# A change to a kernel

A Trainium2 kernel in raw Bass. Each change is traced through the code before it is run; then its result is given, and at the end why.

## The inputs

From the reference program:

~~~python
D_MODEL = 1024
BATCH = 1
SEQ = 1024
DEPTH = 1
N_ATT_HEADS = 4
QK_DIM = 64
V_DIM = 2 * QK_DIM
ATT_QK_WIDTH = N_ATT_HEADS * 2 * QK_DIM
ATT_WIDTH = N_ATT_HEADS * V_DIM
POOL_WINDOWS = (2, 4, 8, 16)
N_POOL_GROUPS = len(POOL_WINDOWS)
POOL_WIDTH = D_MODEL - ATT_WIDTH
POOL_GROUP_DIM = POOL_WIDTH // N_POOL_GROUPS
MIX_WIDTH = ATT_WIDTH + POOL_WIDTH
IN_WIDTH = 2 * ATT_QK_WIDTH + ATT_WIDTH + POOL_WIDTH
N_BUCKETS = 32
MAX_DISTANCE = 128
Q_BLOCK = 128
N_EXPERTS = 32
TOP_K = 4
D_FF = D_MODEL
SWIGLU_LIMIT = 7.0
SWIGLU_ALPHA = 1.702
EXPERT_BLOCK = 128
EPS = 1e-5
kernel_name = "hybrid_diffattn_pool_moe_encoder"
_drawn_inputs = setup_inputs
def setup_inputs(seed: int = 0) -> dict:
    key = jax.random.key(seed)
    ks = jax.random.split(key, 24)
    nrm = lambda k, shape, s: jax.random.normal(k, shape, jnp.float32) * s
    L, D, E, F = DEPTH, D_MODEL, N_EXPERTS, D_FF
    return {
        "x": nrm(ks[0], (BATCH, SEQ, D), 1.0),
        "rel_table": nrm(ks[1], (N_BUCKETS, N_ATT_HEADS), 0.5),
        "norm1": 1.0 + nrm(ks[2], (L, D), 0.05),
        "w_in": nrm(ks[3], (L, D, IN_WIDTH), D ** -0.5),
        "lambda_q1": nrm(ks[4], (L, QK_DIM), 0.1),
        "lambda_k1": nrm(ks[5], (L, QK_DIM), 0.1),
        "lambda_q2": nrm(ks[6], (L, QK_DIM), 0.1),
        "lambda_k2": nrm(ks[7], (L, QK_DIM), 0.1),
        "subln_g": 1.0 + nrm(ks[8], (L, V_DIM), 0.05),
        "w_pool": nrm(ks[9], (L, N_POOL_GROUPS, POOL_GROUP_DIM, POOL_GROUP_DIM), POOL_GROUP_DIM ** -0.5),
        "pool_scale": 1.0 + nrm(ks[10], (L, POOL_WIDTH), 0.1),
        "w_out": nrm(ks[11], (L, MIX_WIDTH, D), MIX_WIDTH ** -0.5),
        "norm2": 1.0 + nrm(ks[12], (L, D), 0.05),
        "w_router": nrm(ks[13], (L, D, E), D ** -0.5),
        "b_router": nrm(ks[14], (L, E), 0.01),
        "w_gate": nrm(ks[15], (L, E, D, F), D ** -0.5),
        "b_gate": nrm(ks[16], (L, E, F), 0.01),
        "w_up": nrm(ks[17], (L, E, D, F), D ** -0.5),
        "b_up": nrm(ks[18], (L, E, F), 0.01),
        "w_down": nrm(ks[19], (L, E, F, D), F ** -0.5),
        "b_down": nrm(ks[20], (L, E, D), 0.01),
        "final_norm": 1.0 + nrm(ks[21], (D,), 0.05),
    }
def setup_inputs(seed=0):
    import zlib
    import numpy as np
    out = dict(_drawn_inputs(seed))
    spreads = {}
    factors = {'b_router': 2.685, 'b_gate': 8.0, 'b_up': 22.55, 'b_down': 8.0}
    for name, (base, spread) in spreads.items():
        noise = np.random.default_rng([zlib.crc32(name.encode()), seed]).standard_normal(out[name].shape)
        drawn = base * np.exp(spread * noise) if base else spread * noise
        out[name] = __import__('jax').numpy.asarray(drawn.astype(out[name].dtype))
    for name, factor in factors.items():
        out[name] = (out[name] * factor).astype(out[name].dtype)
    return out
~~~

## The kernel

This version passes the check below. Parts that the changes do not touch are left out, as marked.

~~~python
import math
from contextlib import ExitStack
import concourse.bass as bass
from concourse import mybir
F32 = mybir.dt.float32
F16 = mybir.dt.float16
BF16 = mybir.dt.bfloat16
I32 = mybir.dt.int32
U32 = mybir.dt.uint32
ALU = mybir.AluOpType
ACT = mybir.ActivationFunctionType
AX_X = mybir.AxisListType.X
P = 128
SEQ = 1024
D = 1024
TT = SEQ // P
DT = D // P
HALF = 512
HEADS = 4
QK = 64
VD = 128
IN_W = 2048
GROUPS = 4
PAD = 8
BUCKETS = 32
BIAS_W = 1920
EXPERTS = 32
TOP_K = 4
CHUNK = 256
MAX_ITEMS = SEQ * TOP_K // CHUNK + EXPERTS
TABLE = MAX_ITEMS + 2
EPS = 1e-5
LAM_INIT = 0.8 - 0.6 * math.exp(-0.3 * 0)
LIMIT = 7.0
ALPHA = 1.702
WIDTHS = (128, 136, 144, 152, 160, 168, 176, 184, 192, 208, 224, 256)
UNITS = HEADS * TT
SETS = 3
def encoder_kernel(nc, t, out):
    with ExitStack() as ctx:
        def sb(name, cols, dt=F32):
            return ctx.enter_context(nc.sbuf_tensor(name, [P, cols], dt))
        def sem(name):
            return ctx.enter_context(nc.semaphore(name))
        def sems(name, n):
            return [sem(f"{name}{i}") for i in range(n)]
        WB = sb("weights", 3 * 8192)
        X = sb("x", 8192)
        Z = sb("work", 19552)
        PS = ctx.enter_context(nc.psum_tensor("psum", [P, 8 * HALF], F32))
        xv = X[:, :].rearrange("p (t d) -> p t d", t=TT)
        def bank(b, n=HALF, at=0):
            return PS[:, b * HALF + at:b * HALF + at + n]
        ident = sb("ident", P)
        gains = sb("gains", 24)
        subg = sb("subg", 1)
        neglam = sb("neglam", 1)
        halfneg = sb("halfneg", 1)
        sumsq = sb("sumsq", TT)
        rstd = sb("rstd", TT)
        meansq = sb("meansq", 2 * TT)
        epsc = sb("epsc", 1)
        rowmax = sb("rowmax", 2 * UNITS)
        negmax = sb("negmax", 2 * UNITS)
        expsum = sb("expsum", 2 * UNITS)
        expinv = sb("expinv", 2 * UNITS)
        mixc = sb("mixc", UNITS)
# ... lines 68 to 74 left out
        hT = WB[:, 16384:24576].rearrange("p (k n) -> p k n", k=DT)
        qT = Z[:, 0:4096].rearrange("p (h n) -> p h n", h=HEADS)
        kT = Z[:, 4096:8192].rearrange("p (h n) -> p h n", h=HEADS)
        vv = Z[:, 8192:12288].rearrange("p (t n) -> p t n", t=TT)
        pT = Z[:, 12288:16448].rearrange("p (g n) -> p g n", g=GROUPS)
        win = Z[:, 16448:18528].rearrange("p (b n) -> p b n", b=2)
        xs = Z[:, 16448:18496].rearrange("p (b n) -> p b n", b=2)
        junk = Z[:, 18528:19552]
        onehot = Z[0:BUCKETS, 8192:10240]
        bvec = Z[0:HEADS, 10240:12288]
        reltab = Z[0:BUCKETS, 4096:4100]
        lamin = Z[:, 0:256].rearrange("p (a b) -> p a b", a=4)
        lamj = Z[:, 256:384].rearrange("p (a b) -> p a b", a=2)
        lamd = Z[:, 384:386]
        lame = Z[:, 386:388]
        grows = Z[0:21, 4224:4352]
        bias = WB[:, 0:HEADS * BIAS_W].rearrange("p (h c) -> p h c", h=HEADS)
        mixT = WB[:, 8192:16384].rearrange("p (c n) -> p c n", c=DT)
        w_out = WB[:, 16384:24576].rearrange("p (c n) -> p c n", c=DT)
        w_pool = Z[:, 18528:19040].rearrange("p (g c) -> p g c", g=GROUPS)
        prob = Z[:, 12288:12288 + SETS * 2048].rearrange("p (s m n) -> p s m n", s=SETS, m=2)
        aT = Z[:, 18528:19552].rearrange("p (k n) -> p k n", k=TT)
        xn = Z[:, 0:2048].rearrange("p (b n) -> p b n", b=2)
        h2T = Z[:, 2048:4096].rearrange("p (b k n) -> p b k n", b=2, k=DT)
        w_r = Z[:, 4096:4352].rearrange("p (k e) -> p k e", k=DT)
        brows = Z[0:EXPERTS, 12288:15360]
        parts = Z[:, 18688:19456].bitcast(BF16)
        parts_e = parts.rearrange("p (e i c) -> p e i c", e=EXPERTS, i=TT)
        parts_i = parts.rearrange("p (e i c) -> p i e c", e=EXPERTS, i=TT)
        pick = Z[:, 6656:7680].rearrange("p (i k e) -> p i k e", i=TT, k=TOP_K)
        gpick = Z[:, 7680:8704].rearrange("p (i k e) -> p i k e", i=TT, k=TOP_K)
        after = Z[:, 8704:8768].bitcast(BF16)
        ones = Z[:, 8768:8832].bitcast(BF16)
        onesf = Z[:, 8832:8960]
        diag = Z[:, 8960:8960 + 3 * TABLE]
        pick0 = Z[:, 16384:17408].bitcast(BF16).rearrange("p (i c) -> p i c", i=TT)
        iota_e = Z[:, 11584:11616]
        iota_p = Z[:, 11616:11617]
        missing = Z[:, 11618:11620]
        b_r = Z[:, 12032:12064]
        gate = Z[:, 12096:12128].rearrange("p (i k) -> p i k", i=TT)
# ... lines 116 to 157 left out
        OUTS = 4
# ... lines 159 to 164 left out
        bvec_d = nc.dram_tensor("bias_rows", [HEADS, 2048], F32)
        brep_d = nc.dram_tensor("bias_rows_repeated", [HEADS, P, 2048], F32)
        xn_d = nc.dram_tensor("normed_rows", [SEQ + CHUNK, D], F32)
        acc_d = nc.dram_tensor("residual_rows", [SEQ + CHUNK, D], F32)
        s_x = sems("x_in", TT)
        s_w = sems("w_in_in", DT)
        s_small = sem("small_in")
# ... lines 172 to 175 left out
        s_bps = sem("bias_psum")
        s_bvec = sem("bias_rows_ready")
        s_bvout = sem("bias_rows_stored")
        s_brep = sem("bias_rows_repeated")
        s_lamin = sem("lambdas_in")
        s_lamd = sem("lambda_dots")
        s_lame = sem("lambda_exps")
        s_lam = sem("lambda_ready")
        s_ss = sem("sumsq_ready")
        s_rstd = sem("rstd_ready")
        s_xs = sem("xs_ready")
        s_xtr = sem("xs_transposed")
        s_hT = sem("hT_ready")
        s_proj = sem("proj_psum")
        s_pa = sem("proj_moved_act")
        s_pd = sem("proj_moved_dve")
        s_pool = sem("pool_ready")
        s_wpool = sem("w_pool_in")
        s_bias = sems("bias_in", HEADS)
        s_wout = sem("w_out_in")
        s_sc = sem("scores_psum")
        s_lg = sem("logits_ready")
        s_nm = sem("negmax_ready")
        s_ex = sem("exp_ready")
        s_a = sem("mixed_probs_ready")
        s_aps = sem("aT_psum")
        s_aT = sem("aT_ready")
        s_o = sem("o_psum")
        s_oc = sem("o_copied")
        s_osq = sem("o_sumsq_ready")
        s_osc = sem("o_scale_ready")
        s_on = sem("o_normed_ready")
        s_ops = sem("oT_psum")
        s_mix = sem("mixT_ready")
        s_y1 = sem("out_proj_psum")
        s_x1 = sem("residual_ready")
        s_ss2 = sem("sumsq2_ready")
# ... lines 213 to 266 left out
        s_pl = sem("pool_step")
        s_act = sem("act_step")
        block = ctx.enter_context(nc.Block())
        N_PROJ = 32
        N_SMALL = 7
        chan_order = [12, 13, 14, 15, 0, 1, 2, 3, 4, 5, 6, 7]
        def proj_out(n):
            half, c = divmod(n, 16)
            cols = slice(half * HALF, (half + 1) * HALF)
            if c < 4:
                return pT[:, c, PAD + half * HALF:PAD + (half + 1) * HALF], 1.0
            if c < 8:
                return qT[:, c - 4, cols], QK ** -0.5
            if c < 12:
                return kT[:, c - 8, cols], 1.0
            return vv[:, half * 4 + c - 12, :], 1.0
        def pool_out(n):
            g, half = divmod(n, 2)
            return mixT[:, 4 + g, half * HALF:(half + 1) * HALF]
        @block.sync
        def _(sp):
            xd = t["x"][0].rearrange("(t p) d -> t p d", p=P)
            wd = t["w_in"][0].rearrange("(k p) n -> k p n", p=P)
            for i in range(4):
                sp.dma_start(xv[:, i, :], xd[i]).then_inc(s_x[i], 16)
            for k in range(DT):
                sp.dma_start(w_in[:, k, :], wd[k]).then_inc(s_w[k], 16)
            for i in range(4, TT):
                sp.dma_start(xv[:, i, :], xd[i]).then_inc(s_x[i], 16)
            sp.wait_ge(s_bvout, 16)
            for h in range(HEADS):
                sp.dma_start(brep_d[h], bvec_d[h:h + 1, :].partition_broadcast(P)).then_inc(s_brep, 16)
            sp.wait_ge(s_brep, 16 * HEADS)
            sp.wait_ge(s_proj, N_PROJ)
            for h in range(HEADS):
                src = bass.AP(brep_d, h * P * 2048 + P - 1, [[2047, P], [1, BIAS_W]])
                sp.dma_start(bias[:, h, :], src).then_inc(s_bias[h], 16)
            sp.dma_start(w_out[:, :, :], t["w_out"][0].rearrange("(c p) n -> p c n", p=P)).then_inc(s_wout, 16)
            sp.wait_ge(s_o, UNITS)
            sp.dma_start(w_r[:, :, :], t["w_router"][0].rearrange("(k p) e -> p k e", p=P)).then_inc(s_small2, 16)
            sp.dma_start(b_r, t["b_router"][0:1, :].partition_broadcast(P)).then_inc(s_small2, 16)
            for n, name in enumerate(("b_gate", "b_up", "b_down")):
                sp.dma_start(brows[:, n * D:(n + 1) * D], t[name][0]).then_inc(s_brow, 16)
            names = ("w_gate", "w_up", "w_down")
            views = [t[name][0].rearrange("e (k p) n -> p e k n", p=P) for name in names]
            sp.wait_ge(s_ops, UNITS)
            sp.dma_start(wex[0][:, :, :], views[0][:, 0, :, :]).then_inc(s_wex[0], 16)
            for i in range(TT + 2):
                sp.wait_ge(s_x1, 2 * min(i, TT - 1) + 2)
                sp.dma_start(acc_d[i * P:(i + 1) * P, :], xv[:, i % TT, :]).then_inc(s_accin, 16)
            for b in range(2):
                sp.wait_ge(s_xnout[b], 16 * TT // 2 + 16)
            sp.wait_ge(s_y1, 2 * TT)
            for m in (1, 2):
                if m == 2:
                    for h in range(2):
                        sp.wait_ge(s_xg[h], 16)
# ... lines 324 to 327 left out
            n_items = sp.value_load(total, min_val=EXPERTS, max_val=MAX_ITEMS)
            with sp.Fori(0, MAX_ITEMS - 1) as j:
                with sp.If(j + 1 < n_items):
                    e = sp.value_load(items[0:1, bass.ds(j + 1, 1)], min_val=0, max_val=EXPERTS - 1)
                    src = [v[:, bass.ds(e, 1), :, :].rearrange("p e k n -> p (e k) n") for v in views]
                    sp.wait_ge(s_gu, 2 * DT * j + DT)
                    sp.dma_start(wex[0][:, :, :], src[0]).then_inc(s_wex[0], 16)
                    sp.wait_ge(s_gu, 2 * DT * j + 2 * DT)
                    sp.dma_start(wex[1][:, :, :], src[1]).then_inc(s_wex[1], 16)
                    sp.wait_ge(s_dps, DT * j + DT)
                    sp.dma_start(wex[2][:, :, :], src[2]).then_inc(s_wex[2], 16)
            sp.wait_ge(s_accin, 16 * (TT + 2))
            sp.wait_ge(s_added, n_items + 1)
            for i in range(TT):
                sp.dma_start(xv[:, i, :], acc_d[i * P:(i + 1) * P, :]).then_inc(s_res[i], 16)
            od = out[0].rearrange("(t p) d -> t p d", p=P)
            for i in range(TT):
# ... lines 345 to 349 left out
        def _(pl):
            step = [0]
            def link(ins):
                step[0] += 1
                ins.then_inc(s_pl, 1)
                pl.wait_ge(s_pl, step[0])
# ... lines 356 to 360 left out
            pl.memset(pT[:, :, 0:PAD], 0.0).then_inc(s_const, 1)
            pl.memset(pT[:, :, PAD + SEQ:], 0.0).then_inc(s_const, 1)
            pl.wait_ge(s_const, 4)
            def rsqrt_mean(dst, src, n, scratch):
                link(pl.tensor_scalar(scratch, src, 1.0 / n, EPS, ALU.mult, ALU.add))
                return pl.tensor_tensor(dst, scratch, halfneg[:, :], ALU.pow)
            for i in range(TT):
                pl.wait_ge(s_ss, i + 1)
                rsqrt_mean(rstd[:, i:i + 1], sumsq[:, i:i + 1], D, meansq[:, i:i + 1]).then_inc(s_rstd, 1)
            pl.wait_ge(s_small, 16 * N_SMALL)
            pl.wait_ge(s_pa, 8 + 2)
            pl.wait_ge(s_pd, 8 + 2)
            for g in range(GROUPS):
                src = pT[:, g, :]
                lo, hi = 1, SEQ + 2 * PAD
                for r in range(g + 1):
                    dst = win[:, r % 2, :]
                    back, ahead = (1, 0) if r == 0 else (1 << (r - 1), 1 << (r - 1))
                    if r:
                        lo, hi = lo + back, hi - ahead
                    link(pl.tensor_tensor(dst[:, lo:hi], src[:, lo - back:hi - back],
                                          src[:, lo + ahead:hi + ahead], ALU.add))
                    src = dst
                mean = win[:, (g + 1) % 2, PAD:PAD + SEQ]
                sums = src[:, PAD:PAD + SEQ]
                tok = pT[:, g, PAD:PAD + SEQ]
                link(pl.tensor_scalar(mean, sums, 1.0 / (2 << g), 0.0, ALU.mult, ALU.add))
                for at, c in ((0, 0), (SEQ - 8, 8)):
                    link(pl.tensor_tensor(mean[:, at:at + 8], sums[:, at:at + 8], edge_v[:, g, c:c + 8], ALU.mult))
                pl.tensor_tensor(tok, mean, tok, ALU.subtract).then_inc(s_pool, 1)
                pl.wait_ge(s_pool, g + 1)
            for u in range(UNITS):
                pl.wait_ge(s_osq, u + 1)
                ms = osq[:, u:u + 1]
                link(pl.tensor_scalar(ms, ms, 1.0 / VD, EPS, ALU.mult, ALU.add))
                link(pl.tensor_tensor(ms, ms, halfneg[:, :], ALU.pow))
                pl.tensor_tensor(oscale[:, u:u + 1], ms, expinv[:, 2 * u:2 * u + 1],
                                 ALU.mult).then_inc(s_osc, 1)
            pl.wait_ge(s_o, UNITS)
            pl.wait_ge(s_aT, UNITS)
            link(pl.memset(ones, 1.0))
            link(pl.memset(after, 1.0))
            pl.affine_select(out=after, in_=after, compare_op=ALU.is_gt, fill=0.0, base=0,
                             pattern=[[1, P]], channel_multiplier=-1).then_inc(s_c2, 1)
            pl.memset(onesf, 1.0).then_inc(s_c2, 1)
            pl.memset(onese, 1.0).then_inc(s_c2, 1)
            exact = dict(allow_small_or_imprecise_dtypes=True)
            pl.iota(iota_e, [[1, EXPERTS]], base=0, channel_multiplier=0, **exact).then_inc(s_c2, 1)
            pl.iota(iota_p, [[1, 1]], base=0, channel_multiplier=1, **exact).then_inc(s_c2, 1)
            pl.iota(iota_c, [[1, CHUNK]], base=0, channel_multiplier=0, **exact).then_inc(s_c2, 1)
            pl.iota(missing, [[P, 2]], base=SEQ + 1, channel_multiplier=1, **exact).then_inc(s_c2, 1)
            pl.iota(parts_e[:, :, :, 0], [[0, EXPERTS], [P, TT]], base=0, channel_multiplier=0, **exact).then_inc(s_tokid, 1)
            pl.iota(parts_e[:, :, :, 1], [[0, EXPERTS], [0, TT]], base=1, channel_multiplier=1, **exact).then_inc(s_tokid, 1)
# ... lines 414 to 417 left out
            def gather_rows(n):
                pl.wait_ge(s_idx, n + 1)
                pl.sem_inc(s_begin, 1)
                for h in range(2):
                    pl.indirect_dma_start(xg[:, h, :], None, xn_d[:, :],
                                          bass.IndirectOffsetOnAxis(idx[:, h:h + 1], 0)).then_inc(s_xg[h], 16)
# ... lines 424 to 433 left out
            for c in (3, 4):
                link(pl.tensor_copy(parts_i[:, :, :, c], rest))
                link(pl.tensor_tensor(rest, rest, parts_i[:, :, :, c], ALU.subtract))
            pl.tensor_copy(parts_i[:, :, :, 5], rest).then_inc(s_parts, 1)
            pl.wait_ge(s_xtp, 4)
# ... lines 439 to 441 left out
            n_items = pl.value_load(total, min_val=EXPERTS, max_val=MAX_ITEMS)
            with pl.Fori(0, MAX_ITEMS) as j:
                with pl.If(j < n_items):
                    gather_rows(j + 2)
                    pl.wait_ge(s_yr, 4 * j + 8)
# ... lines 447 to 456 left out
        def _(act):
# ... lines 458 to 462 left out
            assert len(small) == N_SMALL
            for dst, src in small:
                act.dma_start(dst, src).then_inc(s_small, 16)
            for n, name in enumerate(("lambda_q1", "lambda_k1", "lambda_q2", "lambda_k2")):
                act.dma_start(lamin[:, n, :], t[name].partition_broadcast(P)).then_inc(s_lamin, 16)
            for i in range(TT):
                act.wait_ge(s_x[i], 16)
                if i:
                    act.wait_ge(s_ss, i)
                act.activation(junk, xv[:, i, :], ACT.Square, accum_out=sumsq[:, i:i + 1]).then_inc(s_ss, 1)
                if i == 3:
                    act.wait_ge(s_lamd, 2)
# ... lines 475 to 481 left out
            for n in range(0, N_PROJ, 2):
                act.wait_ge(s_proj, n + 1)
                dst, scale = proj_out(n)
                act.activation(dst, bank(4 + n % 4), ACT.Copy, scale=scale).then_inc(s_pa, 1)
            act.wait_ge(s_ss, TT)
            act.dma_start(w_pool[:, :, :], t["w_pool"][0].rearrange("g c d -> c g d")).then_inc(s_wpool, 16)
            for n in range(0, 2 * GROUPS, 2):
                act.wait_ge(s_proj, N_PROJ + n + 1)
                act.activation(pool_out(n), bank(4 + n % 4), ACT.Copy,
                               scale=gains[:, 16 + n // 2:17 + n // 2]).then_inc(s_pa, 1)
            def exps(u, m):
                c = 2 * u + m
                act.wait_ge(s_nm, c + 1)
                pr = prob[:, u % SETS, m, :]
                act.activation(pr, pr, ACT.Exp, bias=negmax[:, c:c + 1],
                               accum_out=expsum[:, c:c + 1]).then_inc(s_ex, 1)
# ... lines 498 to 528 left out
            for i in range(TT):
# ... lines 530 to 540 left out
                if i < 2:
                    act.dma_start(xn_d[SEQ + i * P:SEQ + (i + 1) * P, :], xn[:, i, :]).then_inc(s_xnout[i], 16)
            act.wait_ge(s_gex, 1)
            act.activation(gate[:, :, :], gate[:, :, :], ACT.Exp).then_inc(s_ge, 1)
# ... lines 545 to 547 left out
            act.sem_inc(s_added, 1)
            with act.Fori(0, MAX_ITEMS) as j:
                with act.If(j < n_items):
                    e = act.value_load(items[0:1, bass.ds(j, 1)], min_val=0, max_val=EXPERTS - 1)
                    act.activation(dcol, ebias_v[:, bass.ds(e, 1), 16:24].rearrange("p e c -> p (e c)"),
# ... lines 553 to 560 left out
                    def move_rows(q):
                        act.wait_ge(s_yps, DT * j + 4 * q + 4)
                        for h in range(2):
                            if q == 0 and h == 0:
                                act.wait_ge(s_added, j + 1)
                                act.wait_ge(s_dest, j + 2)
                            act.activation(yrow[:, h, q * HALF:(q + 1) * HALF], bank(6 - 2 * q + h),
                                           ACT.Copy, scale=dgate[:, h:h + 1]).then_inc(s_yr, 1)
                    for d in range(DT):
# ... lines 570 to 577 left out
            for i in range(TT):
                act.wait_ge(s_res[i], 16)
                if i:
                    act.wait_ge(s_frms, i)
                act.activation(fjunk, xv[:, i, :], ACT.Square, accum_out=fsum[:, i:i + 1]).then_inc(s_fss, 1)
                act.wait_ge(s_fss, i + 1)
                act.activation(frms[:, i:i + 1], fsum[:, i:i + 1], ACT.Sqrt, bias=epsc[:, :],
                               scale=1.0 / D).then_inc(s_frms, 1)
        @block.vector
        def _(dve):
            step = [0]
            def link(ins):
                step[0] += 1
                ins.then_inc(s_dve, 1)
                dve.wait_ge(s_dve, step[0])
# ... lines 593 to 596 left out
            for c in range(4):
                dve.wait_ge(s_bps, c + 1)
                dve.tensor_copy(bvec[:, c * HALF:(c + 1) * HALF], PS[0:HEADS, (1 + c) * HALF:(2 + c) * HALF]).then_inc(s_bvec, 1)
            dve.wait_ge(s_lamin, 64)
            for n in range(2):
# ... lines 602 to 604 left out
            dve.wait_ge(s_lame, 1)
            link(dve.tensor_tensor(neglam[:, :], lame[:, 1:2], lame[:, 0:1], ALU.subtract))
            dve.tensor_scalar(neglam[:, :], neglam[:, :], -LAM_INIT, None, ALU.add).then_inc(s_lam, 1)
            def gain_cols(first, q):
                return gains[:, first + 4 * q:first + 4 * q + 4].unsqueeze(2).to_broadcast([P, 4, P])
            def tok_tile(i):
                dve.wait_ge(s_rstd, i + 1)
                if i >= 2:
                    dve.wait_ge(s_xtr, 2 * i - 2)
                dve.tensor_scalar(xs[:, i % 2, :], xv[:, i, :], rstd[:, i:i + 1], None, ALU.mult).then_inc(s_xs, 1)
                for q in range(2):
                    n = 2 * i + q
                    dve.wait_ge(s_xtr, n + 1)
                    dve.tensor_tensor(hT[:, 4 * q:4 * q + 4, i * P:(i + 1) * P],
                                      bank(n % 4).rearrange("p (k c) -> p k c", k=4), gain_cols(0, q),
                                      ALU.mult).then_inc(s_hT, 1)
            def proj_moves(half):
                for n in range(half * 16 + 1, half * 16 + 16, 2):
                    dve.wait_ge(s_proj, n + 1)
                    dst, scale = proj_out(n)
                    dve.tensor_scalar(dst, bank(4 + n % 4), scale, None, ALU.mult).then_inc(s_pd, 1)
            for i in range(4):
                tok_tile(i)
            dve.wait_ge(s_bvout, 16)
            proj_moves(0)
            for i in range(4, TT):
                tok_tile(i)
            proj_moves(1)
            for n in range(1, 2 * GROUPS, 2):
                dve.wait_ge(s_proj, N_PROJ + n + 1)
                dve.tensor_scalar(pool_out(n), bank(4 + n % 4), gains[:, 16 + n // 2:17 + n // 2], None,
                                  ALU.mult).then_inc(s_pd, 1)
            def logits(u, m):
                h, i = divmod(u, TT)
                c = 2 * u + m
                dve.wait_ge(s_sc, c + 1)
                if u == 0:
                    dve.wait_ge(s_proj, N_PROJ + 2 * GROUPS)
                if i == 0:
                    dve.wait_ge(s_bias[h], 16)
                if u >= SETS:
                    dve.wait_ge(s_aps, u - SETS + 1)
                at = (TT - 1 - i) * P
                dve.tensor_tensor_reduce(out=prob[:, u % SETS, m, :], in0=PS[:, 2 * m * HALF:(2 * m + 2) * HALF],
                                         in1=bias[:, h, at:at + SEQ], scale=1.0, scalar=-3.0e38, op0=ALU.add,
                                         op1=ALU.max, accum_out=rowmax[:, c:c + 1]).then_inc(s_lg, 1)
                dve.wait_ge(s_lg, c + 1)
                dve.tensor_scalar(negmax[:, c:c + 1], rowmax[:, c:c + 1], -1.0, None, ALU.mult).then_inc(s_nm, 1)
            for s in range(UNITS + 4):
# ... lines 654 to 657 left out
                    u = s - 1
                    dve.wait_ge(s_ex, 2 * u + 2)
                    link(dve.reciprocal(expinv[:, 2 * u:2 * u + 2], expsum[:, 2 * u:2 * u + 2]))
                    link(dve.scalar_tensor_tensor(mixc[:, u:u + 1], expsum[:, 2 * u:2 * u + 1], neglam[:, :],
                                                  expinv[:, 2 * u + 1:2 * u + 2], ALU.mult, ALU.mult))
                    pr = prob[:, u % SETS]
                    dve.scalar_tensor_tensor(pr[:, 0, :], pr[:, 1, :], mixc[:, u:u + 1], pr[:, 0, :],
                                             ALU.mult, ALU.add).then_inc(s_a, 1)
                if 0 <= s - 3 < UNITS:
                    u = s - 3
                    dve.wait_ge(s_osc, u + 1)
                    dve.tensor_scalar(obuf[:, u % 3, :], obuf[:, u % 3, :], oscale[:, u:u + 1], None,
                                      ALU.mult).then_inc(s_on, 1)
            def residual(i):
                for q in range(2):
                    n = 2 * i + q
                    dve.wait_ge(s_y1, n + 1)
                    part = xv[:, i, q * HALF:(q + 1) * HALF]
                    dve.tensor_tensor(part, bank(n % 4), part, ALU.add).then_inc(s_x1, 1)
            def router(i):
                for q in range(2):
                    n = 2 * i + q
                    dve.wait_ge(s_xnps, n + 1)
                    if i >= 2:
                        dve.wait_ge(s_rps, i - 1)
                    dve.tensor_tensor(h2T[:, i % 2, 4 * q:4 * q + 4, :],
                                      bank(4 + n % 2).rearrange("p (k c) -> p k c", k=4), gain_cols(8, q),
                                      ALU.mult).then_inc(s_h2, 1)
            def top_k(i):
                dve.wait_ge(s_rps, i + 1)
                dve.tensor_tensor(logit[:, i, :], bank(6 + i % 2, EXPERTS), b_r, ALU.add).then_inc(s_lgt, 1)
                dve.wait_ge(s_lgt, i + 1)
                link(dve.max(top[:, i, :], logit[:, i, :]))
                link(dve.max_index(topi[:, i, :], top[:, i, :], logit[:, i, :]))
                link(dve.tensor_copy(topf[:, i, :], topi[:, i, 0:TOP_K]))
                link(dve.tensor_tensor(pick[:, i, :, :], iota_e.unsqueeze(1).to_broadcast([P, TOP_K, EXPERTS]),
                                       topf[:, i, :].unsqueeze(2).to_broadcast([P, TOP_K, EXPERTS]), ALU.is_equal))
                with nc.allow_low_precision(reason="sums of one 1 at most"):
                    dve.tensor_reduce(mask[:, i, :], pick[:, i, :, :].rearrange("p k e -> p e k"), AX_X,
                                      ALU.add).then_inc(s_mask, 1)
                if i == TT - 1:
                    dve.tensor_tensor(gate[:, :, :], top[:, :, 0:TOP_K], top[:, :, 0:1].to_broadcast([P, TT, TOP_K]),
                                      ALU.subtract).then_inc(s_gex, 1)
            dve.wait_ge(s_small2, 32)
            dve.wait_ge(s_c2, 7)
# ... lines 703 to 718 left out
            def item_slots(e, first_slot):
                return dve.tensor_scalar(col, slot[:, :, e].rearrange("p i e -> p (i e)"), first_slot, None,
                                         ALU.subtract)
            def compare(dst=pickT):
                for i in range(TT):
                    last = dve.tensor_scalar(dst[:, i, :], iota_c, col[:, i:i + 1], None, ALU.is_equal)
                last.then_inc(s_pick, 1)
            link(item_slots(slice(0, 1), 1.0))
            compare(pick0)
            def row_numbers(chain):
                chain(dve.scalar_tensor_tensor(empty, new[:, 0:2], 1.0, missing, ALU.is_lt, ALU.mult))
                chain(dve.scalar_tensor_tensor(new[:, 0:2], new[:, 0:2], -1.0, empty, ALU.add, ALU.add))
                dve.tensor_copy(idx, new[:, 0:2]).then_inc(s_idx, 1)
            def move_index(n, chain):
                dve.wait_ge(s_ips, n + 1)
                chain(dve.tensor_reduce(new.rearrange("p (a h) -> p h a", a=2),
                                        bank(6, 12).rearrange("p (h a c) -> p h a c", h=2, a=2), AX_X, ALU.add))
                row_numbers(chain)
            dve.wait_ge(s_rank, 2)
            link(dve.tensor_copy(cnt, bank(4, EXPERTS)))
            link(dve.tensor_scalar(nit, cnt, float(CHUNK), 1.0, ALU.is_gt, ALU.add))
            for c in range(2, SEQ // CHUNK):
                link(dve.scalar_tensor_tensor(nit, cnt, float(c * CHUNK), nit, ALU.is_gt, ALU.add))
            dve.wait_ge(s_ips0, 1)
# ... lines 743 to 746 left out
            step[0] += 1
            link(dve.tensor_tensor(shift, endi, nit, ALU.subtract))
            link(dve.tensor_scalar(shift, shift, -float(CHUNK), 1.0, ALU.mult, ALU.add))
            link(dve.tensor_scalar(is_exp, endi, iota_p, None, ALU.is_le))
# ... lines 751 to 758 left out
            link(dve.scalar_tensor_tensor(of_p[:, 2:3], iota_p, float(CHUNK), ofc[:, 1:2], ALU.mult, ALU.add))
            link(dve.tensor_tensor(of_p[:, 1:2], ofc[:, 0:1], of_p[:, 2:3], ALU.subtract))
            for n in range(3):
                dve.tensor_scalar(diag[:, n * TABLE:(n + 1) * TABLE], ident[:, 0:TABLE], of_p[:, n:n + 1], None,
                                  ALU.mult).then_inc(s_diag, 1)
            def shift_index(n):
                dve.tensor_copy(nextitem, new).then_inc(s_dest, 1)
                dve.wait_ge(s_dest, n + 1)
            for n in range(3):
                dve.wait_ge(s_btp, n + 1)
                eb = ebias_v[:, :, 8 * n:8 * n + 8].rearrange("p e c -> p c e")
                ps = bank(n, DT * EXPERTS).rearrange("p (c e) -> p c e", c=DT)
                dve.tensor_scalar(eb, ps, 1.0 if n == 1 else 0.0, None, ALU.add).then_inc(s_eb, 1)
            def move_xT(n):
                for q in range(4):
                    h, k = divmod(q, 2)
                    dve.wait_ge(s_xtp, 4 * n + q + 1)
                    dve.tensor_tensor(xT[:, 4 * k:4 * k + 4, h * P:(h + 1) * P],
                                      bank(4 + q).rearrange("p (k c) -> p k c", k=4), gain_cols(8, k),
                                      ALU.mult).then_inc(s_xT, 1)
            dve.wait_ge(s_tps, 1)
            dve.tensor_copy(first, bank(3, TABLE, 2 * TABLE)).then_inc(s_tab, 1)
            dve.tensor_copy(items, PS[0:1, 3 * HALF:3 * HALF + 2 * TABLE]).then_inc(s_tab, 1)
            dve.wait_ge(s_tab, 2)
            e1 = dve.value_load(items[0:1, 1:2], min_val=0, max_val=EXPERTS - 1)
# ... lines 784 to 792 left out
            PER = 7
            n_items = dve.value_load(total, min_val=EXPERTS, max_val=MAX_ITEMS)
            with dve.Fori(0, MAX_ITEMS) as j:
                with dve.If(j < n_items):
                    local = [0]
                    def chain(ins):
                        local[0] += 1
                        ins.then_inc(s_dve, 1)
                        dve.wait_ge(s_dve, j * PER + (LOOP0 + local[0]))
# ... lines 802 to 816 left out
                    for f in range(DT + 1):
# ... lines 818 to 823 left out
                        if f >= 1:
                            dve.wait_ge(s_ucl, DT * j + f)
                            dve.scalar_tensor_tensor(actT[:, f - 1, :], gtmp[:, (f - 1) % 3, :], 1.0 - LIMIT,
                                                     sgT[:, f - 1, :], ALU.max, ALU.mult).then_inc(s_upd, 1)
                    dve.wait_ge(s_added, j + 1)
                    chain(dve.tensor_copy(dest, nextitem[:, 0:2]))
# ... lines 830 to 837 left out
            for i in range(TT):
# ... lines 839 to 841 left out
                if i >= OUTS:
                    dve.wait_ge(s_out[i % OUTS], 16 * (i // OUTS))
                dve.scalar_tensor_tensor(fout[:, i % OUTS, :], xv[:, i, :], frs[:, i:i + 1], gfin, ALU.mult,
                                         ALU.mult).then_inc(s_fo, 1)
        @block.tensor
        def _(pe):
# ... lines 848 to 850 left out
            for c in range(4):
                pe.matmul(PS[0:HEADS, (1 + c) * HALF:(2 + c) * HALF], reltab, onehot[:, c * HALF:(c + 1) * HALF],
                          start=True, stop=True).then_inc(s_bps, 1)
            def transposes(i):
                pe.wait_ge(s_xs, i + 1)
                if i == 0:
                    pe.wait_ge(s_bvec, 4)
# ... lines 858 to 866 left out
            def bank_free(n):
                if n >= 4:
                    pe.wait_ge((s_pa, s_pd)[n % 2], (n - 4) // 2 + 1)
            def proj_step(n, k):
                half, c = divmod(n, 16)
                if c < 12:
                    ch = chan_order[c]
                    lhs, rhs = w_in[:, k, ch * P:(ch + 1) * P], hT[:, k, half * HALF:(half + 1) * HALF]
                else:
                    i = half * 4 + c - 12
                    lhs, rhs = hT[:, k, i * P:(i + 1) * P], w_in[:, k, 2 * HALF:3 * HALF]
                return pe.matmul(bank(4 + n % 4), lhs, rhs, start=(k == 0), stop=(k == DT - 1))
            for i in range(4):
                transposes(i)
            pe.wait_ge(s_hT, 8)
            for k in range(DT):
                pe.wait_ge(s_w[k], 16)
                for n in range(4):
                    mm = proj_step(n, k)
                    if k == DT - 1:
                        mm.then_inc(s_proj, 1)
            for n in range(4, N_PROJ):
                if n == 16:
                    for i in range(4, TT):
                        transposes(i)
                    pe.wait_ge(s_hT, 16)
                bank_free(n)
                for k in range(DT):
                    mm = proj_step(n, k)
                mm.then_inc(s_proj, 1)
            pe.wait_ge(s_wpool, 16)
            for n in range(2 * GROUPS):
                g, half = divmod(n, 2)
                pe.wait_ge(s_pool, g + 1)
                bank_free(N_PROJ + n)
                pe.matmul(bank(4 + n % 4), w_pool[:, g, :], pT[:, g, PAD + half * HALF:PAD + (half + 1) * HALF],
                          start=True, stop=True).then_inc(s_proj, 1)
            for s in (s_pa, s_pd):
                pe.wait_ge(s, (N_PROJ + 2 * GROUPS) // 2)
            def scores(u, m):
                h, i = divmod(u, TT)
                if u >= 1:
                    pe.wait_ge(s_lg, 2 * (u - 1) + m + 1)
                rows = slice(m * QK, (m + 1) * QK)
                for c in range(2):
                    mm = pe.matmul(bank(2 * m + c), qT[rows, h, i * P:(i + 1) * P],
                                   kT[rows, h, c * HALF:(c + 1) * HALF], start=True, stop=True)
                mm.then_inc(s_sc, 1)
            for s in range(UNITS + 4):
                if s < UNITS:
                    scores(s, 0)
                if 0 <= s - 2 < UNITS:
                    u = s - 2
                    pe.wait_ge(s_a, u + 1)
                    if u >= 1:
                        pe.wait_ge(s_aT, u)
                    for k in range(TT):
                        mm = pe.transpose(bank(4 + k // 4, P, (k % 4) * P), prob[:, u % SETS, 0, k * P:(k + 1) * P],
                                          ident[:, :])
                    mm.then_inc(s_aps, 1)
                if 0 <= s - 4 < UNITS:
                    u = s - 4
                    pe.wait_ge(s_on, u + 1)
                    if u >= 1:
                        pe.wait_ge(s_mix, u)
# ... lines 932 to 944 left out
            def out_proj(i):
                for q in range(2):
                    n = 2 * i + q
                    if n >= 4:
                        pe.wait_ge(s_x1, n - 3)
                    for c in range(DT):
                        mm = pe.matmul(bank(n % 4), mixT[:, c, i * P:(i + 1) * P], w_out[:, c, q * HALF:(q + 1) * HALF],
                                       start=(c == 0), stop=(c == DT - 1))
                    mm.then_inc(s_y1, 1)
            def xn_transposes(i):
                pe.wait_ge(s_xn, i + 1)
                for q in range(2):
                    n = 2 * i + q
                    if n >= 2:
                        pe.wait_ge(s_h2, n - 1)
                    for c in range(4):
                        k = 4 * q + c
                        mm = pe.transpose(bank(4 + n % 2, P, c * P), xn[:, i % 2, k * P:(k + 1) * P], ident[:, :])
                    mm.then_inc(s_xnps, 1)
            def router(i):
                pe.wait_ge(s_h2, 2 * i + 2)
                if i >= 2:
                    pe.wait_ge(s_lgt, i - 1)
                for k in range(DT):
                    mm = pe.matmul(bank(6 + i % 2, EXPERTS), h2T[:, i % 2, k, :], w_r[:, k, :],
                                   start=(k == 0), stop=(k == DT - 1))
                mm.then_inc(s_rps, 1)
# ... lines 972 to 983 left out
            def rank(i):
                pe.wait_ge(s_mask, i + 1)
                for b in range(i + 1):
                    mm = pe.matmul(bank(5, EXPERTS, i * EXPERTS), after if b == i else ones, mask[:, b, :],
                                   start=(b == 0), stop=(b == i))
                return mm
            for i in range(TT - 1):
                rank(i)
# ... lines 992 to 1002 left out
            def index(n, e, width=6, b=6, picks=pickT):
                pe.wait_ge(s_pick, n + 1)
                for h in range(2):
                    for i in range(TT):
                        mm = pe.matmul(bank(b, width, h * width), picks[:, i, h * P:(h + 1) * P],
                                       parts_e[:, e, i, 0:width].rearrange("p e c -> p (e c)"),
                                       start=(i == 0), stop=(i == TT - 1))
                return mm
            def row_transposes(n):
                for q in range(4):
                    h, k4 = divmod(q, 2)
                    if k4 == 0:
                        pe.wait_ge(s_xg[h], 16 * n + 16)
                    for c in range(4):
                        k = 4 * k4 + c
                        mm = pe.transpose(bank(4 + q, P, c * P), xg[:, h, k * P:(k + 1) * P], ident[:, :])
                    mm.then_inc(s_xtp, 1)
            pe.wait_ge(s_tokid, 3)
            pe.wait_ge(s_lgt, TT)
            index(0, slice(0, 1), 3, picks=pick0).then_inc(s_ips0, 1)
            pe.wait_ge(s_diag, 3)
            pe.matmul(bank(3, 3 * TABLE), onesf, diag, start=True, stop=True).then_inc(s_tps, 1)
            pe.wait_ge(s_idx, 1)
            row_transposes(0)
            pe.wait_ge(s_tab, 2)
            pe.wait_ge(s_parts, 1)
            index(0, slice(0, 1), b=3, picks=pick0).then_inc(s_ips, 1)
            pe.wait_ge(s_xT, 4)
            index(1, bass.ds(pe.value_load(items[0:1, 1:2], min_val=0, max_val=EXPERTS - 1), 1)).then_inc(s_ips, 1)
# ... lines 1032 to 1034 left out
            def item(j, width):
                def product(m, f, src):
                    for k in range(DT):
                        if m == 2 and f == 0:
                            pe.wait_ge(s_upd, DT * j + k + 1)
                        mm = pe.matmul(bank(f % 4, width), wex[m][:, k, f * P:(f + 1) * P], src[:, k, 0:width],
                                       start=(k == 0), stop=(k == DT - 1))
                    return mm
# ... lines 1043 to 1060 left out
                def y_transposes(d):
                    pe.wait_ge(s_yT, DT * j + d + 1)
                    if d == 0:
                        pe.wait_ge(s_xT, 4 * j + 8)
                    for h in range(2 if width > P else 1):
                        mm = pe.transpose(bank((6 if d < 4 else 4) + h, P, (d % 4) * P),
                                          yT[:, d % 2, h * P:(h + 1) * P], ident[:, :])
                    mm.then_inc(s_yps, 1)
# ... lines 1069 to 1082 left out
            with pe.Fori(0, MAX_ITEMS) as j:
                with pe.If(j < n_items):
                    n_tok = pe.snap(tokens, min_val=-SEQ * TOP_K, max_val=SEQ * TOP_K)
                    def by_width(lo, hi):
                        if hi - lo == 1:
                            item(j, WIDTHS[lo])
                            return
                        mid = 1 if lo == 0 else (lo + hi) // 2
                        with pe.If(n_tok < WIDTHS[mid - 1]):
                            by_width(lo, mid)
                        with pe.Else():
                            by_width(mid, hi)
                    by_width(0, len(WIDTHS))
def kernel(**inputs):
# ... lines 1097 to 1106 left out
    at = np.concatenate([np.arange(8), np.arange(SEQ - 8, SEQ)])
    edges = []
    for w in (2, 4, 8, 16):
        lo, hi = np.maximum(at - w // 2, 0), np.minimum(at - w // 2 + w - 1, SEQ - 1)
# ... lines 1111 to 1113 left out
    for name, a in list(inputs.items()) + [("onehot", onehot), ("edges", edges)]:
        a = np.ascontiguousarray(a)
        arrays[f"in_{name}"] = a
        aps[name] = nc.dram_tensor(f"in_{name}", a.shape, mb.dt.from_np(a.dtype), kind="ExternalInput").ap()
    out = nc.dram_tensor("out_rows", (1, SEQ, D), mb.dt.float32, kind="ExternalOutput").ap()
# ... lines 1119 to 1122 left out
~~~

## The check

Each version is built for the chip and then run in the instruction-level simulator with its race detector on. The run must end, and the outputs must be finite and agree with the reference within bounds. A version can fail by a data race, a semaphore race, a deadlock, NaN or inf, wrong values, a read of memory that it has not written, or a refusal by the build. The simulator fills memory that was never written with NaN and refuses most reads of bytes that still belong to an earlier tile. The race detector takes semaphore waits and drains, with what follows from them, as order. Queue order serves between TensorE's matmuls and transposes, except in the row-tile case below; on another engine it does not order a compute instruction's write after an earlier compute instruction's read, whatever the distance. It also counts as data races, when nothing orders them, two engines on one PSUM bank and 32-partition quadrant, reads included; two matmuls from different row tiles of one tiling mode into one bank and quadrant; and two Pool instructions in which different Q7 cores both read or both write the same 16 partitions, the cores being counted from each operand's start partition. A wait on an engine's compute instruction covers its earlier compute instructions. Most reads of SBUF or PSUM bytes last written under another tensor's name are refused, padding included.

## Change 1, to the kernel above

~~~diff
--- before.py
+++ after.py
@@ -3,7 +3,7 @@
 import concourse.bass as bass
 from concourse import mybir
 F32 = mybir.dt.float32
-F16 = mybir.dt.float16
+F32R = mybir.dt.float32r
 BF16 = mybir.dt.bfloat16
 I32 = mybir.dt.int32
 U32 = mybir.dt.uint32
@@ -44,8 +44,14 @@
             return ctx.enter_context(nc.semaphore(name))
         def sems(name, n):
             return [sem(f"{name}{i}") for i in range(n)]
+        def rounded(name, cols):
+            with nc.sbuf_tensor(name, [P, cols], F32R) as mem:
+                return mem
+        WBr = rounded("weights_rounded", 3 * 8192)
         WB = sb("weights", 3 * 8192)
+        Xr = rounded("x_rounded", 8192)
         X = sb("x", 8192)
+        Zr = rounded("work_rounded", 19552)
         Z = sb("work", 19552)
         PS = ctx.enter_context(nc.psum_tensor("psum", [P, 8 * HALF], F32))
         xv = X[:, :].rearrange("p (t d) -> p t d", t=TT)
@@ -94,6 +100,26 @@
         w_pool = Z[:, 18528:19040].rearrange("p (g c) -> p g c", g=GROUPS)
         prob = Z[:, 12288:12288 + SETS * 2048].rearrange("p (s m n) -> p s m n", s=SETS, m=2)
         aT = Z[:, 18528:19552].rearrange("p (k n) -> p k n", k=TT)
+        SPLIT_OPS = 12
+        def columns(mem, *starts):
+            return [mem[:, c:c + SEQ] for c in starts]
+        x_place = columns(Xr, *range(0, 6 * SEQ, SEQ))
+        stacks = [x_place, columns(WBr, *range(16384, 16384 + 6 * SEQ, SEQ)), x_place,
+                  columns(Xr, 6 * SEQ, 7 * SEQ) + columns(Zr, 0, 1024, 4096, 5120)]
+        def split_steps(h, eng):
+            q, k, st = qT[:, h, :], kT[:, h, :], stacks[h]
+            rows = [slice(m * QK, (m + 1) * QK) for m in range(2)]
+            def hi(dst, src, m, to):
+                return lambda: eng.tensor_copy(dst[rows[to], :], src[rows[m], :])
+            def lo(dst, src, high, m, to):
+                return lambda: eng.tensor_tensor(dst[rows[to], :], src[rows[m], :],
+                                                 high[rows[m], :].bitcast(F32), ALU.subtract)
+            both = range(2)
+            return ([hi(st[m], q, m, m) for m in both] + [hi(st[2 + m], k, m, m) for m in both]
+                    + [lo(st[m], q, st[m], m, 1 - m) for m in both]
+                    + [lo(st[4 + m], k, st[2 + m], m, m) for m in both]
+                    + [hi(st[2 + m], k, m, 1 - m) for m in both]
+                    + [lo(st[4 + m], k, st[2 + m], m, 1 - m) for m in both])
         xn = Z[:, 0:2048].rearrange("p (b n) -> p b n", b=2)
         h2T = Z[:, 2048:4096].rearrange("p (b k n) -> p b k n", b=2, k=DT)
         w_r = Z[:, 4096:4352].rearrange("p (k e) -> p k e", k=DT)
@@ -191,6 +217,8 @@
         s_pd = sem("proj_moved_dve")
         s_pool = sem("pool_ready")
         s_wpool = sem("w_pool_in")
+        s_split0 = sem("head_0_split")
+        s_split = sem("head_split")
         s_bias = sems("bias_in", HEADS)
         s_wout = sem("w_out_in")
         s_sc = sem("scores_psum")
@@ -301,7 +329,12 @@
             for h in range(HEADS):
                 src = bass.AP(brep_d, h * P * 2048 + P - 1, [[2047, P], [1, BIAS_W]])
                 sp.dma_start(bias[:, h, :], src).then_inc(s_bias[h], 16)
+            sp.wait_ge(s_sc, 4 * TT)
             sp.dma_start(w_out[:, :, :], t["w_out"][0].rearrange("(c p) n -> p c n", p=P)).then_inc(s_wout, 16)
+            for i in range(TT):
+                if i in (0, 6):
+                    sp.wait_ge(s_sc, (6 if i == 0 else 8) * TT)
+                sp.dma_start(xv[:, i, :], xd[i]).then_inc(s_x[i], 16)
             sp.wait_ge(s_o, UNITS)
             sp.dma_start(w_r[:, :, :], t["w_router"][0].rearrange("(k p) e -> p k e", p=P)).then_inc(s_small2, 16)
             sp.dma_start(b_r, t["b_router"][0:1, :].partition_broadcast(P)).then_inc(s_small2, 16)
@@ -389,7 +422,20 @@
                     link(pl.tensor_tensor(mean[:, at:at + 8], sums[:, at:at + 8], edge_v[:, g, c:c + 8], ALU.mult))
                 pl.tensor_tensor(tok, mean, tok, ALU.subtract).then_inc(s_pool, 1)
                 pl.wait_ge(s_pool, g + 1)
+            pl.wait_ge(s_proj, N_PROJ)
+            for h in (1, 2, 3):
+                pl.wait_ge((s_pa, s_pd)[h % 2], 15)
+            splits = [s for h in (1, 2, 3) for s in split_steps(h, pl)]
             for u in range(UNITS):
+                h, i = divmod(u, TT)
+                if h < HEADS - 1 and i < SPLIT_OPS // 2:
+                    if i == 0 and h == 1:
+                        pl.wait_ge(s_sc, 2 * TT)
+                    if u:
+                        pl.wait_ge(s_osc, u)
+                    for n in (2 * i, 2 * i + 1):
+                        splits[SPLIT_OPS * h + n]().then_inc(s_split, 1)
+                        pl.wait_ge(s_split, SPLIT_OPS * h + n + 1)
                 pl.wait_ge(s_osq, u + 1)
                 ms = osq[:, u:u + 1]
                 link(pl.tensor_scalar(ms, ms, 1.0 / VD, EPS, ALU.mult, ALU.add))
@@ -623,6 +669,17 @@
                     dve.wait_ge(s_proj, n + 1)
                     dst, scale = proj_out(n)
                     dve.tensor_scalar(dst, bank(4 + n % 4), scale, None, ALU.mult).then_inc(s_pd, 1)
+                    if n >= 25:
+                        if n == 25:
+                            dve.wait_ge(s_pa, 13)
+                            dve.wait_ge(s_ss, TT)
+                            dve.wait_ge(s_xs, TT)
+                        for _ in range(SPLIT_OPS // 4):
+                            if done[0] >= 2:
+                                dve.wait_ge(s_split0, done[0] - 1)
+                            split0[done[0]]().then_inc(s_split0, 1)
+                            done[0] += 1
+            split0, done = list(split_steps(0, dve)), [0]
             for i in range(4):
                 tok_tile(i)
             dve.wait_ge(s_bvout, 16)
@@ -673,6 +730,8 @@
                     n = 2 * i + q
                     dve.wait_ge(s_y1, n + 1)
                     part = xv[:, i, q * HALF:(q + 1) * HALF]
+                    if q == 0:
+                        dve.wait_ge(s_x[i], 32)
                     dve.tensor_tensor(part, bank(n % 4), part, ALU.add).then_inc(s_x1, 1)
             def router(i):
                 for q in range(2):
@@ -907,10 +966,13 @@
                 h, i = divmod(u, TT)
                 if u >= 1:
                     pe.wait_ge(s_lg, 2 * (u - 1) + m + 1)
-                rows = slice(m * QK, (m + 1) * QK)
+                if i == 0 and m == 0:
+                    pe.wait_ge(s_split if h else s_split0, SPLIT_OPS * max(h, 1))
                 for c in range(2):
-                    mm = pe.matmul(bank(2 * m + c), qT[rows, h, i * P:(i + 1) * P],
-                                   kT[rows, h, c * HALF:(c + 1) * HALF], start=True, stop=True)
+                    for part in (2, 4):
+                        mm = pe.matmul(bank(2 * m + c), stacks[h][m][:, i * P:(i + 1) * P],
+                                       stacks[h][part + m][:, c * HALF:(c + 1) * HALF],
+                                       start=(part == 2), stop=(part == 4))
                 mm.then_inc(s_sc, 1)
             for s in range(UNITS + 4):
                 if s < UNITS:
~~~

### Trace

1. The hunks, in order.
- `F16` becomes `F32R`.
- `rounded` makes `WBr`, `Xr`, `Zr`, each opened and closed just before `WB`, `X`, `Z`.
- `stacks` and `split_steps` give six [128,1024] operands per head and twelve copy or subtract steps.
- Semaphores `s_split0` and `s_split` are added.
- SP: `w_out` waits for `s_sc` 32; the eight `xv` tiles are loaded again on `s_x`.
- Pool: heads 1 to 3 are split inside the unit loop.
- DVE: head 0 is split in `proj_moves(1)`; `residual` waits for `s_x[i]` 32.
- PE: `scores` waits for the splits and runs two matmuls per bank.

2. Storage. `with nc.sbuf_tensor(name, [P, cols], F32R) as mem: return mem` releases the memory on return, and the tensor allocated next has the same byte size. `WBr`/`WB`, `Xr`/`X` and `Zr`/`Z` are therefore meant to share addresses, with no growth. If they do, every overlap needs both ordering and a name check.

3. The algebra. For head h and half m, `st[m]` holds q_hi in rows m and q_lo in rows 1-m. `st[2+m]` holds k_hi in both halves, from steps 2+m and 8+m. `st[4+m]` holds k_lo in both, from steps 6+m and 10+m. All 128 rows of all six are written. The two matmuls sum (q_hi+q_lo)·k_hi and (q_hi+q_lo)·k_lo over 128 rows, which is the old 64-row product. The `1 - m` placement agrees with this, and the parts reconstruct q and k closely.

4. DVE split of head 0. Are q and k complete at n=25? Head 0 uses n=4, 20 for q and n=8, 24 for k, all even and moved by ACT. n=24 is the 13th even move, and `dve.wait_ge(s_pa, 13)` covers it. Targets are `Xr` 0..6143, over X tiles 0..5. ACT's Square reads end with `s_ss` TT, and DVE's own reads with `s_xs` TT. Both waits stand before the first write. n=25, 27, 29, 31 run three steps each, so 12.

5. Are the steps ordered among themselves? Step d waits for `s_split0` d-1, so steps up to d-2 are complete. Step 4 reads step 0's output, step 5 step 1's, 6 and 7 read 2 and 3, and 10 and 11 also read 2 and 3. The nearest dependence is four apart. Steps 8 and 9 write rows no other step touched. The VectorE page of the Trainium skill warns that two SBUF inputs starting in different quadrants can hang; here `src[rows[m], :]` and `high[rows[m], :]` start at the same partition. Only the output moves.

6. Pool sources. Head 1's last chunks are n=21 and 25, head 2's n=22 and 26, head 3's n=23 and 27. The waits of 15 on `s_pd`, `s_pa`, `s_pd` reach n=29 or n=28, past all of them. Head 1's target, `WBr` 16384..22527, lies over `hT`; its last readers are projections, and `pl.wait_ge(s_proj, N_PROJ)` ends those. The earlier row transposes and hT writes come before those projections.

7. Pool reuse. Head 2 overwrites head 0's `x_place`: at u=8, `pl.wait_ge(s_sc, 2 * TT)` waits for 16, which is both halves of units 0..7. Head 3 starts at u=16 on X tiles 6, 7 and `Zr` 0, 1024, 4096, 5120. Those Z columns are q and k of heads 0 and 1. Head 0's DVE readers precede the PE scores whose `s_sc` 16 was awaited; head 1's Pool readers were awaited through `s_split`. `scores` no longer reads q or k directly. X tiles 6 and 7 were last read by ACT and DVE before the hT and projection chain ended. Head 3's sources at 3072 and 7168 stay intact.

8. Do different Q7 cores race, since outputs change partition half? Each split is followed by `pl.wait_ge(s_split, SPLIT_OPS * h + n + 1)`. Before the first of a unit, `pl.wait_ge(s_osc, u)` closes the previous unit's unlinked multiply; at u=0 the pooling ended with its `s_pool` wait. Reads and writes are thus separated in both directions.

9. Can PE and Pool wait on each other? At s=8, `scores(8, 0)` needs `s_split` 12. The last two steps run at Pool u=5, after `s_osc` 5, which needs unit 4's o product and `osq`. The PE s-4 stage at s=8 transposes normalised unit 4; only printed score and prob-transpose work precedes it in that trip, so unit 4's o product lies in an earlier trip, before the wait. DVE's s=7 trip waits for unit 4's `s_osc` before it starts the next unit. ACT therefore cannot need unit 8 first: that dependence would already stop the passing version. Heads 2 and 3 repeat with u=13 before unit 16 and u=21 before unit 24: `s_split` 24 and 36. No cycle follows.

10. PE operands. The waits are `s_split0` 12, then `s_split` 12, 24, 36. Each bank receives start at part 2 and stop at part 4 before the other column half's bank begins. Both operands are F32R, starting at partition 0, with free sizes 128 and 512 and fp32 PSUM output. Full rows also remove the old two row tiles. `s_sc` still gets one increment per (u, m), on the last matmul; TensorE's ordered completion covers the earlier three. The Trainium skill does not say whether Pool may write this dtype; it gives no refusal either.

11. Reloads. `w_out` overlaps head 1's stack and waits for `s_sc` 32, exactly the end of unit 15. X tiles 0..5 wait for 48, the end of head 2; tiles 6, 7 for 64, the end of head 3. Can the second `s_x` increment meet ACT's wait for 16? It is issued after scores that depend on `s_ss` TT, so that wait is past. `dve.wait_ge(s_x[i], 32)` stands before the q=0 add and covers q=1 of the same tile. The bytes are then X by name, fully rewritten.

12. The other names. `w_out` rewrites all 8192 columns under WB. `xn` is written under Z before its transposes. `w_r` is loaded after `s_o` 32, later than the last scores on PE. Z columns just above 4352 belong partly to left-out definitions, which show no printed read before a write.

13. Weighing. No printed access lacks an order, and all counts meet their waits. The riskiest new access is Pool's head 3 overwrite of q and k in `Zr`, closed by `pl.wait_ge(s_sc, 2 * TT)` and the per-step `s_split` waits. The remaining doubt is builder treatment of F32R on Pool and of the released tensors, and any left-out use of `F16`. The forecast is a pass.

Verdict before the run: it passes the check (chance of passing: 77 in 100).

### Result

The version passed the check.

## Why change 1 passed

A near version failed with a data race:

~~~text
RaceCondition: Serialization hazard (Pool instruction with Q7 core 4 writing SBUF partitions 64-79 then Pool instruction with Q7 core 0 writing SBUF partitions 64-79): the earlier instruction is Pool instruction #63 and engine Pool is only synchronized with Pool instructions through #62 when the current instruction issues; two Q7 cores both reading, or both writing, the same 16 SBUF partitions at the same time can corrupt data and hang the Pool engine (seen on trn2 hardware). Make the Pool engine wait for the earlier instruction's completion before it issues the current one.
Earlier instruction:
[cut]
~~~

From that version to this one:

~~~diff
--- before.py
+++ after.py
@@ -432,4 +432,6 @@
                     if i == 0 and h == 1:
                         pl.wait_ge(s_sc, 2 * TT)
+                    if u:
+                        pl.wait_ge(s_osc, u)
                     for n in (2 * i, 2 * i + 1):
                         splits[SPLIT_OPS * h + n]().then_inc(s_split, 1)
~~~

The near version broke at the seam between Pool's per-unit scale chain and the new splits. The last Pool instruction of a unit, `pl.tensor_tensor(oscale[:, u:u + 1], ms, ...)`, only increments `s_osc`; it is not linked. Its operands start at partition 0, so core 4 writes partitions 64-79. In the next unit a split whose output is `dst[rows[1], :]` starts at partition 64, so core 0 writes 64-79.

The near version has no wait there. Its message names Pool instruction #63 as unsynchronised and #62 as synchronised. That fits the multiply, preceded by the linked `pow`. The message, as far as it is printed, does not name the source lines. The likely pair is the multiply of unit 1 and step 4, `lo(st[m], q, st[m], m, 1 - m)` with m=0, the first split of unit 2. Steps 0 and 2, which open units 0 and 1, write `rows[0]`, where the cores match.

`if u: pl.wait_ge(s_osc, u)` makes Pool wait for the previous multiply. Inside a unit, `pl.wait_ge(s_split, SPLIT_OPS * h + n + 1)` does the same after every split. The rule, from the check and the message, is that two Pool instructions in which different cores both read or both write the same 16 partitions need a completion wait or an explicit drain between them.

The trace in hindsight. Step 8 decided it: it asked about cores changing partition half and named `pl.wait_ge(s_osc, u)` as closing the unlinked multiply, the very line the near version lacks. Step 13 ranked the head 3 overwrite in `Zr` as riskiest; the run shows the `s_osc` seam as a place that does break.

Step 9 rested partly on left-out PE lines when it placed unit 4's o product in an earlier trip, and on inference for ACT. Step 12 rested on left-out writes of `xn`.

For the simulator, the pass settles the doubts on F32R outputs from Pool, the released tensors and the missing `F16`. The chip's behaviour is not run.

To carry over. When Pool instructions whose outputs start at partition 64 are inserted among ones that start at 0, check for an explicit drain, or for a completion wait on the Pool instruction just before each, including one that increments a semaphore only for another engine.
